# A change to a kernel

A Trainium2 kernel in raw Bass. Each change is traced through the code before it is run; then its result is given, and at the end why.

## The inputs

From the reference program:

~~~python
D_MODEL = 1024
BATCH = 1
SEQ = 256
DEPTH = 2
CHUNK = 64
N_MIXERS = 2
MIX_WIDTH = D_MODEL // 2
SGU_CHUNK = 128
SGU_HEADS = 4
SGU_HEAD_DIM = MIX_WIDTH // SGU_HEADS
CONV_WIDTH = 3
N_MEM = 256
XA_HEADS = 4
XA_HEAD_DIM = MIX_WIDTH // XA_HEADS
N_EXPERTS = 16
N_GROUPS = 4
GROUP_SIZE = N_EXPERTS // N_GROUPS
TOP_K = 2
D_EXPERT = D_MODEL // 2
N_A = (DEPTH + 1) // 2
N_B = DEPTH // 2
ALPHA = (2 * DEPTH) ** 0.25
BETA = (8 * DEPTH) ** -0.25
LN_EPS = 1e-5
H_A = 8
NOPE = 64
ROPE_D = 32
V_A = 64
Q_LORA = 256
KV_LORA = 128
W_A = H_A * V_A
H_B = 8
HD_B = 64
W_B = H_B * HD_B
H_C = 8
HD_C = 64
W_C = H_C * HD_C
DECAY_LORA = 64
AAA_LORA = 64
MV_LORA = 32
SHIFT_COLS = 3 * W_C + DECAY_LORA + AAA_LORA
ROPE_THETA = 10000.0
Q_BLOCK = 128
RWKV_DECAY_SCALE = 0.606531
GN_EPS = 64e-5
EPS = 1e-6
NEG_INF = -1e30
IN_SIZES = (Q_LORA, KV_LORA, ROPE_D, W_A,
            W_B, W_B, W_B, H_B, W_B,
            SHIFT_COLS, W_C,
            3 * D_MODEL)
IN_COLS = sum(IN_SIZES)
def setup_inputs(seed=0):
    out = dict(first_inputs(seed))
    for name, value in second_inputs(seed + 1).items():
        if name != "x":
            out[name + "_2"] = value
    return out
def setup_inputs(seed=0):
    import zlib
    import numpy as np
    out = dict(_drawn_inputs(seed))
    spreads = {}
    factors = {'sgu_ln_g': 3.352,
     'sgu_b': 2.82,
     'mla_qa_g_2': 8.0,
     'mla_kva_g_2': 8.0,
     'mla_q_g_2': 8.0,
     'mla_knope_g_2': 8.0,
     'mla_krope_g_2': 8.0,
     'fox_q_g_2': 8.0,
     'fox_k_g_2': 8.0,
     'rwkv_k_k_2': 4.502,
     'rwkv_lnx_g_2': 6.327,
     'rwkv_lnx_b_2': 6.379}
    for name, (base, spread) in spreads.items():
        noise = np.random.default_rng([zlib.crc32(name.encode()), seed]).standard_normal(out[name].shape)
        drawn = base * np.exp(spread * noise) if base else spread * noise
        out[name] = __import__('jax').numpy.asarray(drawn.astype(out[name].dtype))
    for name, factor in factors.items():
        out[name] = (out[name] * factor).astype(out[name].dtype)
    return out
~~~

## The kernel

This version passes the check below. Parts that the changes do not touch are left out, as marked.

~~~python
import concourse.bass as bass
from concourse import mybir
from contextlib import ExitStack
P = 128
T = 256
TT = T // P
D = 1024
KD = D // P
MIX = 512
KM = MIX // P
NHX = 4
XSCALE = P ** -0.5
NE, NG, GS = 16, 4, 4
F = 512
DEPTH = 2
ALPHA = (2 * DEPTH) ** 0.25
LN_EPS, RMS_EPS, GN_EPS = 1e-5, 1e-6, 64e-5
NH = 8
HC = 64
NOPE, ROPE, QK = 64, 32, 96
HALF = ROPE // 2
FOXK = 66
LAT = 416
CH = 64
DECAY = -0.606531
# ... lines 26 to 33 stand in the diff
C_ID, C_STRICT, C_INCL, C_BLOCK, C_TRI, C_ONES, C_ALPHA, C_LEV = [P * n for n in range(8)]
LEVELS = 6
C_CAUSAL = C_LEV + LEVELS * P
C_SCAN = C_CAUSAL + 3 * P
C_SGU = C_SCAN + 4 * P
C_COS = C_SGU + P
# ... lines 40 to 46 stand in the diff
W0, A0, KK, KA, RK, V0 = range(6)
R_SGUG, R_SGUB, R_SGUBIAS, R_RB = 0, MIX, 2 * MIX, 3 * MIX
NROWA = R_RB + NE
ROWS = {}
NROWS = 0
for _name, _n in (("norm", D), ("qa", 256), ("kva", 128), ("q", QK), ("kn", NOPE), ("kr", ROPE), ("fq", HC),
                  ("fk", HC), ("bf", NH), ("lg", MIX), ("lb", MIX)):
    ROWS[_name] = (NROWS, _n)
    NROWS += _n
def two_blocks(nc, x0, x0T, memT0, sguT, wfirst0, wfirst1, wmoe, wsecond, wff, lora, rw, consts, colp, rowa, lnrows, rows2, out):
# ... lines 57 to 59 left out
    AX = mybir.AxisListType.X
    MUL, ADD, SUB, MAX, MIN = ALU.mult, ALU.add, ALU.subtract, ALU.max, ALU.min
    ctx = ExitStack()
    with ctx:
        def sb(name, n):
            return ctx.enter_context(nc.sbuf_tensor(name, [P, n], f32))[:, :]
        semaphores = {}
        def sem(name):
            if name not in semaphores:
                semaphores[name] = ctx.enter_context(nc.semaphore(name))
            return semaphores[name]
        def v3(ap, a):
            return ap.rearrange("p (a b) -> p a b", a=a)
        def v4(ap, a, b):
            return ap.rearrange("p (a b c) -> p a b c", a=a, b=b)
        ring = sb("ring", RING * SLOT)
# ... lines 76 to 87 stand in the diff
            def __init__(self, at=0):
                self.at = at
            def __call__(self, *shape):
                n = 1
                for s in shape:
                    n *= s
                ap = arena[:, self.at:self.at + n]
                self.at += n
                assert self.at <= ARENA, self.at
                if len(shape) == 2:
                    return v3(ap, shape[0])
                if len(shape) == 3:
                    return v4(ap, shape[0], shape[1])
                return ap
        def bc(ap, *shape):
            return ap.to_broadcast(list(shape))
        def mat(c):
            return cst[:, c:c + P]
        def mat4(c):
            return bc(mat(c).unsqueeze(1), P, 4, P)
        ident = mat(C_ID)
        def per_channel(ap, n):
            return bc(ap.unsqueeze(2), P, ap.shape[1], n)
        def per_column(ap, n):
            return bc(ap.unsqueeze(1), P, n, ap.shape[1])
        S_BN, S_MV, S_VAR, S_RSTD = small[:, 0:24], small[:, 24:28], small[:, 28:60], small[:, 60:92]
        S_MX, S_NM, S_SUM, S_RS = small[:, 92:108], small[:, 108:124], small[:, 124:140], small[:, 140:156]
# ... lines 115 to 136 stand in the diff
        rlT, klT, vlT = sh[:, 0:4, :], sh[:, 4:8, :], sh[:, 8:12, :]
        lora_sb = c2(1152)
        wup, vdown, vup = lora_sb[:, 0:512], v3(lora_sb[:, 512:640], 4), lora_sb[:, 640:1152]
        wff_sb = c2(KD, NH)
        oT = c2(4, T)
        vfirst = c2(4, T)
        merged = y_nat
        base2 = c2.at
        ca = Carve(base2)
# ... lines 146 to 169 left out
        def flat2(ap):
            return ap.rearrange("p a b -> p (a b)")
# ... lines 172 to 187 left out
        bank_full = [sem(f"bank_full{b}") for b in range(8)]
        bank_free = [sem(f"bank_free{b}") for b in range(8)]
        dve_step, act_step = sem("dve_step"), sem("act_step")
# ... lines 191 to 194 left out
            def next(self, name):
                self.seen[name] = self.seen.get(name, 0) + 1
                return self.seen[name]
            def sends(self, s):
                first = 1 if s in bank_free else 0
                self.sent[s.name] = self.sent.get(s.name, first) + 1
                self.last, self.value = s, self.sent[s.name]
                return 1
        class TensorCounts(Counts):
# ... lines 204 to 209 left out
            def reuse(self, b):
                self.uses[b] += 1
                return self.uses[b]
            def used(self, b):
                return self.uses[b] + 1
            def close(self):
                if self.open:
# ... lines 217 to 223 stand in the diff
            def load(src, width):
                nonlocal n
                if n >= RING:
                    sp.wait_ge(sem("ring_free"), n - RING + 1)
                s = n % RING
                sp.dma_start(ring[:, s * SLOT:s * SLOT + width], src).then_inc(sem(f"ring_full{s}"), 16)
                n += 1
            sp.dma_start(x_nat, x0).then_inc(sem("x_loaded"), 16)
            for i in range(DEPTH):
                at = 0
# ... lines 234 to 246 stand in the diff
                    load(wsecond[l, :, at:at + width], width)
                    at += width
            sp.wait_ge(sem("x_ready"), 2 * DEPTH + DEPTH)
            sp.dma_start(out, x_nat).then_inc(sem("out_stored"), 16)
            sp.wait_ge(sem("out_stored"), 16)
        @block.gpsimd
        def _(pool):
            pool.dma_start(cst, consts).then_inc(sem("cst_loaded"), 16)
            pool.dma_start(xT, x0T).then_inc(sem("xT_loaded"), 16)
            pool.dma_start(memT, memT0).then_inc(sem("memT_loaded"), 16)
            pool.dma_start(col, colp).then_inc(sem("par_loaded"), 16)
# ... lines 258 to 267 stand in the diff
                pool.dma_start(lora_sb, lora[l, :, :]).then_inc(sem("lora_loaded"), 16)
                pool.dma_start(wff_sb, wff[l, :, :, :]).then_inc(sem("lora_loaded"), 16)
        @block.tensor
        def _(pe_eng):
            pe = TensorCounts()
            def mark(ins, full):
                if full is not None:
                    ins.then_inc(bank_full[full], 1)
                elif pe.pending:
                    pe.pending -= 1
                    ins.then_inc(sem("ring_free"), 1)
            def mm(o, lhsT, rhs, start=True, stop=True, full=None, loose=False):
                mark(nc.tensor.matmul(o, lhsT, rhs, start=start, stop=stop, skip_group_check=loose), full)
            def tr(o, i, full=None):
                mark(nc.tensor.transpose(o, i, ident), full)
# ... lines 283 to 288 left out
            def transpose_tokens(src):
                for g, b in enumerate((0, 5, 1, 6)):
                    tt, half = g // 2, g % 2
                    pe_eng.wait_ge(bank_free[b], pe.reuse(b))
# ... lines 293 to 322 left out
            for i in range(DEPTH):
# ... lines 324 to 358 left out
                for h in range(NHX):
                    pe_eng.wait_ge(sem("p_ready"), pe.next("p_ready"))
                    b = 5 + h % 3
                    pe_eng.wait_ge(bank_free[b], pe.reuse(b))
# ... lines 363 to 368 left out
                    pe_eng.wait_ge(bank_free[4], pe.reuse(4))
# ... lines 370 to 383 left out
                transpose_tokens(x_nat)
                if i == 0:
                    pe_eng.wait_ge(sem("par_loaded"), 64)
                pe_eng.wait_ge(bank_free[5], pe.reuse(5))
                bank = banks[5]
                for tt in range(TT):
# ... lines 390 to 451 stand in the diff
                    for g in range(4):
                        tt, hg = g // 2, g % 2
                        pe_eng.wait_ge(bank_free[bs[g]], pe.reuse(bs[g]))
                        bank = banks[bs[g]]
                        for h in range(4):
                            tr(bank[0:kdim, h * P:(h + 1) * P], src[:, tt, hg * 4 + h, 0:kdim], full=bs[g] if h == 3 else None)
# ... lines 458 to 464 left out
            def scores(kdim):
                for h in range(NH):
                    b = h % NDB
                    pe_eng.wait_ge(bank_free[b], pe.reuse(b))
# ... lines 469 to 471 left out
            def apply(vn):
                for h in range(NH):
# ... lines 474 to 476 left out
                    pe_eng.wait_ge(bank_free[b], pe.reuse(b))
# ... lines 478 to 715 left out
        def _(act_eng):
            act = Counts()
            act.shifts = 0
            def copy_out(o, b, bank_ap, func=ACT.Copy):
                act_eng.wait_ge(bank_full[b], act.next(("full", b)))
                nc.scalar.activation(o, bank_ap, func).then_inc(bank_free[b], act.sends(bank_free[b]))
# ... lines 722 to 729 left out
            for i in range(DEPTH):
# ... lines 731 to 734 left out
                if i == 0:
# ... lines 736 to 738 left out
                    act_eng.wait_ge(bank_full[5], act.next(("full", 5)))
                    nc.scalar.activation(vv[:, 1, :], banks[5][:, :], ACT.Gelu).then_inc(bank_free[5], act.sends(bank_free[5]))
                    act_eng.wait_ge(act.last, act.value)
                    nc.scalar.activation(S_MARK[:, 0:1], vv[:, 1, 0:1], ACT.Copy).then_inc(sem("gelu_done"), act.sends(sem("gelu_done")))
                    roots(2)
                else:
# ... lines 745 to 748 left out
                    act_eng.wait_ge(act.last, act.value)
                    nc.scalar.activation(S_MARK[:, 0:1], cgT[:, 3, 0:1], ACT.Copy).then_inc(sem("gelu_done"), act.sends(sem("gelu_done")))
                for h in range(NHX):
                    act_eng.wait_ge(sem("max_ready"), act.next("max_ready"))
                    for tt in range(TT):
                        ins = nc.scalar.activation(xsc[:, h, tt, :], xsc[:, h, tt, :], ACT.Exp, bias=S_NM[:, h * TT + tt:h * TT + tt + 1],
                                                   scale=XSCALE, accum_out=S_SUM[:, h * TT + tt:h * TT + tt + 1])
                    ins.then_inc(sem("exp_done"), act.sends(sem("exp_done")))
                for h in range(NHX):
                    b = 5 + h % 3
                    copy_out(xPT[:, h, :, :], b, v3(banks[b][:, :], 2))
                roots(2)
                turned_x()
                act_eng.wait_ge(bank_full[5], act.next(("full", 5)))
# ... lines 763 to 778 stand in the diff
                    act_shift(5 + m, 2)
            def act_shift(b, tiles):
                if act.shifts:
                    act_eng.wait_ge(sem("shift_done"), act.next("shift_done"))
                act.shifts += 1
                act_eng.wait_ge(bank_full[b], act.next(("full", b)))
                nc.scalar.activation(pcol[:, 0:tiles, 1:T + 1], v3(banks[b][:, 0:tiles * T], tiles), ACT.Copy).then_inc(bank_free[b], act.sends(bank_free[b]))
                act_eng.wait_ge(act.last, act.value)
                nc.scalar.activation(S_MARK[:, 0:1], pcol[:, tiles - 1, T:T + 1], ACT.Copy).then_inc(sem("shift_in"), act.sends(sem("shift_in")))
# ... lines 788 to 794 left out
            def softmax():
                for half in range(2):
                    act_eng.wait_ge(sem("max_ready"), act.next("max_ready"))
                    for h in range(4):
                        for tt in range(TT):
                            at = half * 8 + tt * 4 + h
                            span = Pm[:, half * 4 + h, 0:P] if tt == 0 else Pm[:, half * 4 + h, P:3 * P]
                            ins = nc.scalar.activation(span, span, ACT.Exp, bias=S_NM[:, at:at + 1], accum_out=S_SUM[:, at:at + 1])
                    ins.then_inc(sem("exp_done"), act.sends(sem("exp_done")))
# ... lines 804 to 877 left out
        def _(dve_eng):
# ... lines 879 to 882 left out
            def copy_out(o, b, bank_ap):
                dve_eng.wait_ge(bank_full[b], dve.next(("full", b)))
                v.tensor_copy(o, bank_ap).then_inc(bank_free[b], dve.sends(bank_free[b]))
# ... lines 886 to 919 left out
            for i in range(DEPTH):
# ... lines 921 to 970 left out
                for n in range(2):
                    for tt in range(TT):
                        b = n + 2 * tt
                        dve_eng.wait_ge(bank_full[b], dve.next(("full", b)))
                        v.scalar_tensor_tensor(y_nat[:, tt, n * 512:(n + 1) * 512], x_nat[:, tt, n * 512:(n + 1) * 512], ALPHA,
                                                        banks[b][:, :], MUL, ADD).then_inc(bank_free[b], dve.sends(bank_free[b]))
# ... lines 977 to 982 left out
                v.tensor_tensor(v3(S_SEL, TT), v3(S_SC, TT), per_column(rowa_sb[:, R_RB:R_RB + NE], TT), ADD).then_inc(dve_step, dve.sends(dve_step))
                dve_eng.wait_ge(dve.last, dve.value)
                pairs = v3(S_BIG[:, 0:48], TT * NG)
                v.tensor_tensor(pairs[:, :, 0:3], sel4[:, :, 1:4], bc(sel4[:, :, 0:1], P, TT * NG, 3), ADD).then_inc(dve_step, dve.sends(dve_step))
                v.tensor_tensor(pairs[:, :, 3:5], sel4[:, :, 2:4], bc(sel4[:, :, 1:2], P, TT * NG, 2), ADD).then_inc(dve_step, dve.sends(dve_step))
                v.tensor_tensor(pairs[:, :, 5:6], sel4[:, :, 3:4], sel4[:, :, 2:3], ADD).then_inc(dve_step, dve.sends(dve_step))
                dve_eng.wait_ge(dve.last, dve.value)
                v.tensor_reduce(S_GSC, pairs, AX, MAX).then_inc(dve_step, dve.sends(dve_step))
                dve_eng.wait_ge(dve.last, dve.value)
                def ranks(vals, a, dst):
                    other = bc(vals.unsqueeze(2), P, a, GS, GS)
                    own = bc(vals.unsqueeze(3), P, a, GS, GS)
                    n = a * GS * GS
                    gt, eq = S_BIG[:, 0:n], S_BIG2[:, 0:n]
                    v.tensor_tensor(v4(gt, a, GS), other, own, ALU.is_gt).then_inc(dve_step, dve.sends(dve_step))
                    v.tensor_tensor(v4(eq, a, GS), other, own, ALU.is_equal).then_inc(dve_step, dve.sends(dve_step))
                    dve_eng.wait_ge(dve.last, dve.value)
                    v.tensor_tensor(v3(eq, a), v3(eq, a), per_column(cst[:, C_TIE:C_TIE + GS * GS], a), MUL).then_inc(dve_step, dve.sends(dve_step))
                    dve_eng.wait_ge(dve.last, dve.value)
                    v.tensor_tensor(gt, gt, eq, ADD).then_inc(dve_step, dve.sends(dve_step))
                    dve_eng.wait_ge(dve.last, dve.value)
# ... lines 1004 to 1034 stand in the diff
            dve_eng.wait_ge(dve.last, dve.value)
            def squares(src, a, n, dst):
                s = v3(sq[:, 0:a * n], a)
                v.tensor_tensor(s, src, src, MUL).then_inc(dve_step, dve.sends(dve_step))
                dve_eng.wait_ge(dve.last, dve.value)
                v.tensor_reduce(dst, s, AX, ADD).then_inc(dve_step, dve.sends(dve_step))
            def mean_eps(at, n, width, eps, last):
                ins = v.tensor_scalar(S_VAR[:, at:at + n], S_VAR[:, at:at + n], 1.0 / width, eps, MUL, ADD)
                if last:
                    ins.then_inc(sem("var_ready"), dve.sends(sem("var_ready")))
                else:
                    ins.then_inc(dve_step, dve.sends(dve_step))
            def scaled(view, r, gain, a, n):
                v.tensor_tensor(view, view, per_channel(r, n), MUL).then_inc(dve_step, dve.sends(dve_step))
                dve_eng.wait_ge(dve.last, dve.value)
                v.tensor_tensor(view, view, per_column(gain, a), MUL).then_inc(dve_step, dve.sends(dve_step))
# ... lines 1051 to 1068 left out
            def shift(l, first, tiles):
# ... lines 1070 to 1072 left out
                for m in range(tiles):
                    mu = 12 + l * CP_LAYER + first + m
                    ins = v.scalar_tensor_tensor(sh[:, first + m, :], dcol[:, m, :], col[:, mu:mu + 1], pcol[:, m, 1:T + 1], MUL, ADD)
# ... lines 1076 to 1082 left out
            def softmax(scale):
                for half in range(2):
# ... lines 1085 to 1089 left out
                    hs, at = slice(4 * half, 4 * half + 4), 8 * half
# ... lines 1091 to 1094 left out
            def normalise():
                for half in range(2):
                    hs, at = slice(4 * half, 4 * half + 4), 8 * half
# ... lines 1098 to 1106 left out
            def merge(first):
                dve_eng.wait_ge(sem("sgm_ready"), dve.next("sgm_ready"))
                for n in range(2):
                    for tt in range(TT):
                        b = n + 2 * tt
                        dve_eng.wait_ge(bank_full[b], dve.next(("full", b)))
                        half = slice(n * 512, (n + 1) * 512)
# ... lines 1114 to 1118 left out
            for l in range(DEPTH):
# ... lines 1120 to 1126 left out
                for tt in range(TT):
                    ins = v.scalar_tensor_tensor(y_nat[:, tt, :], x_nat[:, tt, :], S_RSTD[:, tt:tt + 1], rowv("norm"), MUL, MUL)
# ... lines 1129 to 1243 left out
                for tt in range(TT):
# ... lines 1245 to 1331 left out
                    for c in chunks:
                        g = 2 * tt + c
                        if g:
                            shape = [64, 4, 2, HC]
# ... lines 1336 to 1379 left out
                for n in range(2):
                    for tt in range(TT):
                        b = n + 2 * tt
                        dve_eng.wait_ge(bank_full[b], dve.next(("full", b)))
                        half = slice(n * 512, (n + 1) * 512)
                        v.tensor_tensor(x_nat[:, tt, half], x_nat[:, tt, half], banks[b][:, :], ADD).then_inc(bank_free[b], dve.sends(bank_free[b]))
                dve_eng.wait_ge(dve.last, dve.value)
                v.tensor_copy(S_BIG[:, 0:1], x_nat[:, 1, D - 1:D]).then_inc(sem("x_ready"), dve.sends(sem("x_ready")))
def constants():
# ... lines 1389 to 1405 left out
    c[:, C_SCAN:C_SCAN + 4 * P] = np.arange(4 * P)[None, :] % CH != 0
    c[:, C_SGU:C_SGU + P] = t // CH >= i // CH
    inv = np.float32(10000.0) ** (-np.arange(0, ROPE, 2, dtype=np.float32) / ROPE)
    ang = np.arange(T, dtype=np.float32)[:, None] * inv[None, :].astype(np.float32)
    for at, f in ((C_COS, np.cos), (C_SIN, np.sin)):
        c[:, at:at + TT * HALF] = f(ang).reshape(TT, P, HALF).transpose(1, 0, 2).reshape(P, -1)
    for j in range(4):
        for m in range(2):
# ... lines 1414 to 1419 stand in the diff
    import concourse.bacc as bacc
    from concourse import mybir
    from concourse.bass_utils import run_bass_kernel_spmd
    a = {k: np.asarray(v) for k, v in inputs.items()}
    def tiles(w):
        k, n = w.shape
        return w.reshape(k // P, P, n).transpose(1, 0, 2).reshape(P, -1)
    def cut(w, edges):
        return [tiles(w[:, lo:hi]) for lo, hi in zip(edges[:-1], edges[1:])]
    def chan(w):
        return w.reshape(-1, P).T
    def cat(parts):
        return np.ascontiguousarray(np.concatenate(parts, axis=1))
# ... lines 1433 to 1443 stand in the diff
    colp = [a["conv_w"][0].reshape(3, 4, P).transpose(2, 1, 0).reshape(P, 12)]
    for l in range(DEPTH):
        w = a["w_in_2"][l]
        def c(lo, n=MIX):
# ... lines 1448 to 1452 left out
        assert [p.shape[1] for p in parts] == LOADS_SECOND
# ... lines 1454 to 1482 left out
~~~

## The check

Each version is built for the chip and then run in the instruction-level simulator with its race detector on. The run must end, and the outputs must be finite and agree with the reference within bounds. A version can fail by a data race, a semaphore race, a deadlock, NaN or inf, wrong values, a read of memory that it has not written, or a refusal by the build. The simulator fills memory that was never written with NaN and refuses most reads of bytes that still belong to an earlier tile. The race detector takes semaphore waits and drains, with what follows from them, as order. Queue order serves between TensorE's matmuls and transposes, except in the row-tile case below; on another engine it does not order a compute instruction's write after an earlier compute instruction's read, whatever the distance. It also counts as data races, when nothing orders them, two engines on one PSUM bank and 32-partition quadrant, reads included; two matmuls from different row tiles of one tiling mode into one bank and quadrant; and two Pool instructions in which different Q7 cores both read or both write the same 16 partitions, the cores being counted from each operand's start partition. A wait on an engine's compute instruction covers its earlier compute instructions. Most reads of SBUF or PSUM bytes last written under another tensor's name are refused, padding included.

## Change 1, to the kernel above

~~~diff
--- before.py
+++ after.py
@@ -26,8 +26,10 @@
 SLOT = 4096
 RING = 4
 PER_EXPERT = 3
-PAIRS = NE * TT + 1
-EPB = 4
+HSIGS = NE + 1
+GSIGS = NG + 1
+GROUP_SLOTS = (("gate", 0), ("up", 0), ("gate", 1), ("up", 1), ("down", 0), ("gate", 2), ("up", 2), ("down", 1),
+               ("gate", 3), ("up", 3), ("down", 2), ("down", 3))
 NDB = 5
 LOADS_FIRST = [[SLOT] * 7, [SLOT] * 8]
 LOADS_SECOND = ([KD * LAT, SLOT, 1536, 1024, SLOT, SLOT, SLOT, SLOT, SLOT, SLOT, SLOT, KD * P] + [SLOT] * 12)
@@ -40,7 +42,8 @@
 C_SIN = C_COS + TT * HALF
 C_SEL = C_SIN + TT * HALF
 C_TIE = C_SEL + 4 * NH
-NCONST = C_TIE + GS * GS
+C_IOTA = C_TIE + GS * GS
+NCONST = C_IOTA + T
 CP_CONV = 0
 CP_LAYER = 13 + 6 * 4
 NCOLP = 12 + DEPTH * CP_LAYER
@@ -76,12 +79,14 @@
         cst = sb("cst", NCONST)
         col = sb("col", NCOLP)
         x_nat = v3(sb("x_nat", TT * D), TT)
-        y_nat = v3(sb("y_nat", TT * D), TT)
-        xT = v3(sb("xT", KD * T), KD)
+        wide = sb("wide", SLOT)
+        y_nat = v3(wide[:, 0:TT * D], TT)
+        xT = v3(wide[:, TT * D:SLOT], KD)
+        spill_w = wide
         rows = sb("rows", NROWS)
         rwt = v3(sb("rwt", KD * NE), KD)
         small = sb("small", 640)
-        ARENA = 24200
+        ARENA = 23950
         arena = sb("arena", ARENA)
         banks = [ctx.enter_context(nc.psum_tensor(f"bank{b}", [P, 512], f32)) for b in range(8)]
         class Carve:
@@ -115,22 +120,34 @@
         S_SC, S_SEL, S_COMB = small[:, 160:192], small[:, 192:224], small[:, 224:256]
         S_GSC, S_GRANK, S_RANK = small[:, 256:264], small[:, 264:272], small[:, 272:304]
         S_BIG, S_BIG2 = small[:, 304:432], small[:, 432:560]
+        S_KEY, S_C4, S_CG, S_CNT = small[:, 560:568], small[:, 568:576], small[:, 576:592], small[:, 592:596]
+        S_CGS, S_KMAX = small[:, 596:600], small[:, 604:606]
+        spill_info = ctx.enter_context(nc.sbuf_tensor("spill_info", [P, 2], mybir.dt.int32))[:, :]
         S_MARK = small[:, 600:604]
         c1 = Carve()
         memT = c1(KD, T)
-        qT, kT = c1(4, T), c1(4, T)
-        vmem = c1(TT, MIX)
+        rowa_sb = c1(NROWA)
+        kT, vmem = c1(4, T), c1(TT, MIX)
+        base1 = c1.at
+        qT = c1(4, T)
         catT = c1(KD, T)
         uT = c1(4, T)
         vv = c1(TT, MIX)
         cgT, tmpT = c1(4, T), c1(4, T)
         hpad = c1(4, T + 2)
         sgw = c1(4, P)
-        rowa_sb = c1(NROWA)
         xsc, xPT = c1(NHX, TT, T), c1(NHX, TT, T)
-        sg, hh = c1(TT, F), c1(TT, F)
-        hT = c1(TT, KM, P)
         bgT = uT
+        ce = Carve(base1)
+        xg = ce(NG, KD, P)
+        og = ce(NG, D)
+        og_spill = ce(D)
+        pick = ce(TT, NG, P)
+        put = ce(TT, NG, P)
+        put_spill = ce(TT, P)
+        sg, hh = ce(F), ce(F)
+        hT = ce(2, KM, P)
+        xg_now = ce(KD, P)
         c2 = Carve()
         gates = c2(2, 4, T)
         sh = c2(13, T)
@@ -217,7 +234,7 @@
                     self.pending += 1
                     self.open = False
         block = ctx.enter_context(nc.Block())
-        per_body = EPB * PER_EXPERT
+        per_body = GS * PER_EXPERT
         @block.sync
         def _(sp):
             n = 0
@@ -234,13 +251,21 @@
                 for width in LOADS_FIRST[i]:
                     load((wfirst0, wfirst1)[i][:, at:at + width], width)
                     at += width
-                with sp.Fori(0, NE // EPB) as j:
+                with sp.Fori(0, NG) as j:
                     for s in range(per_body):
                         sp.wait_ge(sem("ring_free"), j * per_body + (n + s - RING + 1))
                         r = (n + s) % RING
                         sp.dma_start(ring[:, r * SLOT:(r + 1) * SLOT],
                                      wmoe[i, j, s, :, :]).then_inc(sem(f"ring_full{r}"), 16)
                 n += NE * PER_EXPERT
+                sp.wait_ge(sem("spill_known"), i + 1)
+                spilt = sp.value_load(spill_info[0:1, 0:1], min_val=0, max_val=NG)
+                group = sp.value_load(spill_info[0:1, 1:2], min_val=0, max_val=NG - 1)
+                with sp.If(spilt > 0):
+                    for s in range(per_body):
+                        if s:
+                            sp.wait_ge(sem(f"spill{i}_ring_free"), s)
+                        sp.dma_start(spill_w, wmoe[i, bass.ds(group, 1), s, :, :]).then_inc(sem(f"spill{i}_ring_full"), 16)
             for l in range(DEPTH):
                 at = 0
                 for width in LOADS_SECOND:
@@ -258,10 +283,16 @@
             pool.dma_start(sgw, sguT).then_inc(sem("par_loaded"), 16)
             pool.dma_start(rowa_sb, rowa[0, :].partition_broadcast(P)).then_inc(sem("par_loaded"), 16)
             pool.dma_start(rwt, rw).then_inc(sem("par_loaded"), 16)
+            xg_flat, now_flat = xg.rearrange("p g k t -> p (g k t)"), xg_now.rearrange("p k t -> p (k t)")
             for n in range(2 * DEPTH):
                 if n:
                     pool.wait_ge(sem("x_ready"), n)
                 pool.dma_start(rows[:, 0:2 * D], lnrows[n, :].partition_broadcast(P)).then_inc(sem("rows_loaded"), 16)
+                if n % 2 == 0:
+                    with pool.Fori(0, NG) as j:
+                        pool.wait_ge(sem("h_ready"), j * GS + (HSIGS * (n // 2) + 1))
+                        pool.wait_ge(sem("silu_done"), j * GS + (HSIGS * (n // 2) + 1))
+                        nc.gpsimd.tensor_copy(now_flat, xg_flat[:, bass.ds(j * (KD * P), KD * P)]).then_inc(sem("tokens_ready"), 1)
             for l in range(DEPTH):
                 pool.wait_ge(sem("x_ready"), 2 * DEPTH + l)
                 pool.dma_start(rows, rows2[l, :].partition_broadcast(P)).then_inc(sem("rows_loaded"), 16)
@@ -390,62 +421,131 @@
                     for k in range(KD):
                         mm(bank[:, tt * NE:(tt + 1) * NE], xT[:, k, tt * P:(tt + 1) * P], rwt[:, k, :],
                            start=k == 0, stop=k == KD - 1, full=5 if tt and k == KD - 1 else None)
+                pe_eng.wait_ge(sem("group_ready"), pe.next("group_ready"))
+                pe_eng.wait_ge(bank_free[0], pe.reuse(0))
+                bank = banks[0]
+                chosen = [S_GRANK[:, tt * NG:(tt + 1) * NG] for tt in range(TT)]
+                mm(bank[:, 0:NG], mat(C_TRI), chosen[0])
+                for at, second in ((NG, C_TRI), (2 * NG, C_ONES)):
+                    mm(bank[:, at:at + NG], mat(C_ONES), chosen[0], stop=False)
+                    mm(bank[:, at:at + NG], mat(second), chosen[1], start=False, full=0 if at > NG else None)
+                pe_eng.wait_ge(sem("slots_ready"), pe.next("slots_ready"))
+                for k, b in enumerate((0, 5, 1, 6, 2, 7, 3, 5)):
+                    pe_eng.wait_ge(bank_free[b], pe.reuse(b))
+                    for tt in range(TT):
+                        mm(banks[b][:, :], x_nat[:, tt, k * P:(k + 1) * P], pick[:, tt, :, :], start=tt == 0, stop=tt == 1,
+                           full=b if tt else None)
+                for tt in range(TT):
+                    b = 6 + tt
+                    pe_eng.wait_ge(bank_free[b], pe.reuse(b))
+                    for g in range(NG):
+                        tr(banks[b][:, g * P:(g + 1) * P], pick[:, tt, g, :], full=b if g == NG - 1 else None)
+                pe_eng.wait_ge(sem("comb_ready"), pe.next("comb_ready"))
+                pe_eng.wait_ge(bank_free[4], pe.reuse(4))
+                for g in range(NG):
+                    for tt in range(TT):
+                        mm(banks[4][:, g * GS:(g + 1) * GS], pick[:, tt, g, :], S_C4[:, tt * GS:(tt + 1) * GS],
+                           start=tt == 0, stop=tt == 1, full=4 if tt and g == NG - 1 else None)
+                pe_eng.wait_ge(sem("spill_known"), i + 1)
+                spilt = pe_eng.value_load(spill_info[0:1, 0:1], min_val=0, max_val=NG)
                 for b in range(8):
                     pe_eng.wait_ge(bank_free[b], pe.used(b))
-                for b in range(4):
-                    pe_eng.wait_ge(bank_free[b], pe.reuse(b))
-                    mm(banks[b][:, :], mat(C_ALPHA), x_nat[:, b // 2, (b % 2) * 512:(b % 2 + 1) * 512], stop=False, loose=True)
                 base = pe.slots
-                with pe_eng.Fori(0, NE // EPB) as j:
-                    def expert_slot(s, kt):
+                def group_products(kind, j, layer, slot_ready):
+                    one = j * GS + (HSIGS * layer + 1)
+                    turned = j * GS + NE * layer
+                    def gate(e):
+                        w = slot_ready(GROUP_SLOTS.index(("gate", e)), KD)
+                        if e == 0:
+                            pe_eng.wait_ge(sem(kind + "tokens_ready"), j + (NG * layer + 1))
+                        pe_eng.wait_ge(sem(kind + "silu_done"), one + e)
+                        for k in range(KD):
+                            ins = nc.tensor.matmul(banks[5][:, :], xg_now[:, k, :], w[:, k, :], start=k == 0, stop=k == KD - 1)
+                            if e == 1 and k == 0:
+                                ins.then_inc(sem(kind + "ring_free"), 1)
+                        ins.then_inc(sem(kind + "gate_full"), 1)
+                    def up(e):
+                        w = slot_ready(GROUP_SLOTS.index(("up", e)), KD)
+                        pe_eng.wait_ge(sem(kind + "h_ready"), one + e)
+                        for k in range(KD):
+                            ins = nc.tensor.matmul(banks[4][:, :], xg_now[:, k, :], w[:, k, :], start=k == 0, stop=k == KD - 1)
+                            if e == 0 and k == 0:
+                                ins.then_inc(sem(kind + "ring_free"), 1)
+                        ins.then_inc(sem(kind + "up_full"), 1)
+                    def turn(e):
+                        pe_eng.wait_ge(sem(kind + "h_ready"), one + (e + 1))
+                        for k in range(KM):
+                            ins = nc.tensor.transpose(banks[6][:, k * P:(k + 1) * P], hh[:, k * P:(k + 1) * P], ident)
+                            if e < GS - 1 and k == 0:
+                                ins.then_inc(sem(kind + "ring_free"), 1)
+                        ins.then_inc(sem(kind + "hT_full"), 1)
+                    def down(e, n):
+                        if n == 0:
+                            down.w = slot_ready(GROUP_SLOTS.index(("down", e)), KM)
+                            pe_eng.wait_ge(sem(kind + "hT_ready"), turned + (e + 1))
+                        if e == 0:
+                            if n == 0:
+                                pe_eng.wait_ge(sem(kind + "og0_ready"), j + (GSIGS * layer + 1))
+                            else:
+                                pe_eng.wait_ge(sem(kind + "og1_ready"), j + (GSIGS * layer + 1))
+                        for k in range(KM):
+                            ins = nc.tensor.matmul(banks[(7, 3)[n]][:, :], hT[:, e % 2, k, :], down.w[:, k, n * 512:(n + 1) * 512],
+                                                   start=e == 0 and k == 0, stop=e == GS - 1 and k == KM - 1)
+                            if n == 0 and k == 0 and e < GS - 1:
+                                ins.then_inc(sem(kind + "ring_free"), 1)
+                        if n == 1:
+                            ins.then_inc(sem(kind + "ring_free"), 1)
+                        elif e == GS - 1:
+                            ins.then_inc(sem(kind + "down_full"), 1)
+                    gate(0)
+                    up(0)
+                    for e in range(1, GS):
+                        gate(e)
+                        turn(e - 1)
+                        up(e)
+                        down(e - 1, 0)
+                        if e == GS - 1:
+                            turn(e)
+                        down(e - 1, 1)
+                    down(GS - 1, 0)
+                    down(GS - 1, 1)
+                with pe_eng.Fori(0, NG) as j:
+                    def ring_slot(s, kt):
                         n = base + s
                         pe_eng.wait_ge(sem(f"ring_full{n % RING}"), j * (16 * per_body // RING) + 16 * (n // RING + 1))
                         return v3(ring[:, (n % RING) * SLOT:(n % RING + 1) * SLOT], kt)
-                    for e in range(EPB):
-                        pair = j * (EPB * TT) + (PAIRS * i + 1 + TT * e)
-                        def gate(tt):
-                            pe_eng.wait_ge(sem("silu_done"), pair + tt)
-                            for k in range(KD):
-                                ins = nc.tensor.matmul(banks[5][:, :], xT[:, k, tt * P:(tt + 1) * P], wg[:, k, :],
-                                                       start=k == 0, stop=k == KD - 1)
-                            ins.then_inc(sem("gate_full"), 1)
-                        def up(tt):
-                            pe_eng.wait_ge(sem("h_ready"), pair + tt)
-                            for k in range(KD):
-                                ins = nc.tensor.matmul(banks[4][:, :], xT[:, k, tt * P:(tt + 1) * P], wu[:, k, :],
-                                                       start=k == 0, stop=k == KD - 1)
-                            ins.then_inc(sem("up_full"), 1)
-                        def turn(tt):
-                            pe_eng.wait_ge(sem("h_ready"), pair + (tt + 1))
-                            for k in range(KM):
-                                ins = nc.tensor.transpose(banks[6 + tt][:, k * P:(k + 1) * P], hh[:, tt, k * P:(k + 1) * P], ident)
-                                if k == 0 and tt == 0:
-                                    ins.then_inc(sem("ring_free"), 1)
-                            ins.then_inc(sem("hT_full"), 1)
-                        def down(tt, n):
-                            if n == 0:
-                                pe_eng.wait_ge(sem("hT_ready"), pair + (tt - i))
-                            for k in range(KM):
-                                ins = nc.tensor.matmul(banks[2 * tt + n][:, :], hT[:, tt, k, :], wd[:, k, n * 512:(n + 1) * 512],
-                                                       start=False, stop=True, skip_group_check=True)
-                                if tt == 0 and n == 0 and k == 0:
-                                    ins.then_inc(sem("ring_free"), 1)
-                            if tt == 1 and n == 1:
-                                ins.then_inc(sem("ring_free"), 1)
-                        wg = expert_slot(3 * e, KD)
-                        gate(0)
-                        wu = expert_slot(3 * e + 1, KD)
-                        up(0)
-                        gate(1)
-                        turn(0)
-                        up(1)
-                        wd = expert_slot(3 * e + 2, KM)
-                        down(0, 0)
-                        turn(1)
-                        down(0, 1)
-                        down(1, 0)
-                        down(1, 1)
+                    group_products("", j, i, ring_slot)
                 pe.slots += NE * PER_EXPERT
+                with pe_eng.If(spilt > 0):
+                    kind = f"spill{i}_"
+                    pe_eng.wait_ge(sem(kind + "slots_ready"), 1)
+                    for k in range(KD):
+                        for tt in range(TT):
+                            nc.tensor.matmul(banks[4 + k // 4][:, (k % 4) * P:(k % 4 + 1) * P], x_nat[:, tt, k * P:(k + 1) * P],
+                                             pick[:, tt, 0, :], start=tt == 0, stop=tt == 1)
+                    for tt in range(TT):
+                        nc.tensor.matmul(banks[6][:, 0:GS], pick[:, tt, 0, :], S_C4[:, tt * GS:(tt + 1) * GS], start=tt == 0, stop=tt == 1)
+                    for tt in range(TT):
+                        ins = nc.tensor.transpose(banks[7][:, tt * P:(tt + 1) * P], pick[:, tt, 0, :], ident)
+                    ins.then_inc(sem(kind + "gathered"), 1)
+                    def spill_slot(s, kt):
+                        pe_eng.wait_ge(sem(f"spill{i}_ring_full"), 16 * (s + 1))
+                        return v3(spill_w, kt)
+                    group_products(kind, 0, 0, spill_slot)
+                    pe_eng.wait_ge(sem(kind + "og0_ready"), 2)
+                    pe_eng.wait_ge(sem(kind + "og1_ready"), 2)
+                pe_eng.wait_ge(sem("og0_ready"), GSIGS * (i + 1))
+                pe_eng.wait_ge(sem("og1_ready"), GSIGS * (i + 1))
+                for b in range(4):
+                    pe_eng.wait_ge(bank_free[b], pe.reuse(b))
+                    for g in range(NG - 1):
+                        mm(banks[b][:, :], put[:, b // 2, g, :], og[:, g, (b % 2) * 512:(b % 2 + 1) * 512], start=g == 0, stop=False, loose=True)
+                with pe_eng.If(spilt > 0):
+                    for b in range(4):
+                        nc.tensor.matmul(banks[b][:, :], put_spill[:, b // 2, :], og_spill[:, (b % 2) * 512:(b % 2 + 1) * 512],
+                                         start=False, stop=False, skip_group_check=True)
+                for b in range(4):
+                    mm(banks[b][:, :], put[:, b // 2, NG - 1, :], og[:, NG - 1, (b % 2) * 512:(b % 2 + 1) * 512], start=False, full=b, loose=True)
             def turn_qk(kdim):
                 pe_eng.wait_ge(sem("qk_ready"), pe.next("qk_ready"))
                 for src, bs in ((qn, (0, 1, 5, 6)), (kn, (2, 3, 7, 5))):
@@ -763,16 +863,43 @@
                 nc.scalar.activation(S_SC, banks[5][:, 0:TT * NE], ACT.Sigmoid).then_inc(bank_free[5], act.sends(bank_free[5]))
                 act_eng.wait_ge(act.last, act.value)
                 nc.scalar.activation(S_MARK[:, 1:2], S_SC[:, 0:1], ACT.Copy).then_inc(sem("scores_ready"), act.sends(sem("scores_ready")))
+                for k, b in ((1, 5), (3, 6), (5, 7), (7, 5)):
+                    copy_out(xg[:, :, k, :], b, v3(banks[b][:, :], NG))
+                for tt in range(TT):
+                    copy_out(put[:, tt, :, :], 6 + tt, v3(banks[6 + tt][:, :], NG))
+                act_eng.wait_ge(sem("spill_known"), i + 1)
+                spilt = act_eng.value_load(spill_info[0:1, 0:1], min_val=0, max_val=NG)
                 nc.scalar.activation(S_MARK[:, 2:3], S_SC[:, 0:1], ACT.Silu).then_inc(sem("silu_done"), 1)
-                with act_eng.Fori(0, NE // EPB) as j:
-                    for e in range(EPB):
-                        pair = j * (EPB * TT) + (NE * TT * i + TT * e)
-                        for tt in range(TT):
-                            act_eng.wait_ge(sem("gate_full"), pair + (tt + 1))
-                            nc.scalar.activation(sg[:, tt, :], banks[5][:, :], ACT.Silu).then_inc(sem("silu_done"), 1)
-                        for tt in range(TT):
-                            act_eng.wait_ge(sem("hT_full"), pair + (tt + 1))
-                            nc.scalar.activation(hT[:, tt, :, :], v3(banks[6 + tt][:, :], KM), ACT.Copy).then_inc(sem("hT_ready"), 1)
+                nc.scalar.activation(S_MARK[:, 3:4], S_SC[:, 0:1], ACT.Copy).then_inc(sem("og0_ready"), 1)
+                def group_gates(kind, j, layer, sums):
+                    before = j * GS + NE * layer
+                    def silu(e):
+                        act_eng.wait_ge(sem(kind + "gate_full"), before + (e + 1))
+                        act_eng.wait_ge(sem(kind + "h_ready"), before + (layer + 1 + e))
+                        nc.scalar.activation(sg, banks[5][:, :], ACT.Silu).then_inc(sem(kind + "silu_done"), 1)
+                    def turned(e):
+                        act_eng.wait_ge(sem(kind + "hT_full"), before + (e + 1))
+                        nc.scalar.activation(hT[:, e % 2, :, :], v3(banks[6][:, :], KM), ACT.Copy).then_inc(sem(kind + "hT_ready"), 1)
+                    silu(0)
+                    for e in range(1, GS):
+                        silu(e)
+                        turned(e - 1)
+                    turned(GS - 1)
+                    act_eng.wait_ge(sem(kind + "down_full"), j + (NG * layer + 1))
+                    nc.scalar.activation(sums, banks[7][:, :], ACT.Copy).then_inc(sem(kind + "og0_ready"), 1)
+                og_flat = flat2(og)
+                with act_eng.Fori(0, NG) as j:
+                    group_gates("", j, i, og_flat[:, bass.ds(j * D, 512)])
+                with act_eng.If(spilt > 0):
+                    kind = f"spill{i}_"
+                    act_eng.wait_ge(sem(kind + "gathered"), 1)
+                    for half in range(2):
+                        nc.scalar.activation(xg_now[:, 4 * half:4 * half + 4, :], v3(banks[4 + half][:, :], 4), ACT.Copy).then_inc(sem(kind + "copied"), 1)
+                    nc.scalar.activation(S_CGS, banks[6][:, 0:GS], ACT.Copy).then_inc(sem(kind + "copied"), 1)
+                    nc.scalar.activation(S_MARK[:, 2:3], S_SC[:, 0:1], ACT.Silu).then_inc(sem(kind + "silu_done"), 1)
+                    nc.scalar.activation(S_MARK[:, 3:4], S_SC[:, 0:1], ACT.Copy).then_inc(sem(kind + "og0_ready"), 1)
+                    nc.scalar.activation(put_spill, v3(banks[7][:, 0:T], TT), ACT.Copy).then_inc(sem(kind + "tokens_ready"), 1)
+                    group_gates(kind, 0, 0, og_spill[:, 0:512])
                 roots(2)
             def shifted_in(n):
                 for m in range(2):
@@ -1004,31 +1131,68 @@
                     v.tensor_reduce(dst, v3(gt, a * GS), AX, ADD).then_inc(dve_step, dve.sends(dve_step))
                     dve_eng.wait_ge(dve.last, dve.value)
                 ranks(v3(S_GSC, TT), TT, S_GRANK)
+                v.tensor_scalar(S_GRANK, S_GRANK, 0.5, None, ALU.is_lt).then_inc(sem("group_ready"), dve.sends(sem("group_ready")))
                 ranks(sel4, TT * NG, S_RANK)
-                v.tensor_scalar(S_GRANK, S_GRANK, 0.5, None, ALU.is_lt).then_inc(dve_step, dve.sends(dve_step))
                 v.tensor_scalar(S_RANK, S_RANK, 1.5, None, ALU.is_lt).then_inc(dve_step, dve.sends(dve_step))
-                dve_eng.wait_ge(dve.last, dve.value)
+                dve_eng.wait_ge(bank_full[0], dve.next(("full", 0)))
+                v.tensor_tensor(S_KEY, banks[0][:, 0:TT * NG], S_GRANK, MUL).then_inc(dve_step, dve.sends(dve_step))
+                v.tensor_scalar(S_CNT, banks[0][:, TT * NG:TT * NG + NG], P + 0.5, None, ALU.is_gt).then_inc(bank_free[0], dve.sends(bank_free[0]))
+                dve_eng.wait_ge(dve.last, dve.value)
+                v.tensor_tensor(pick.rearrange("p a g t -> p (a g) t"), per_column(cst[:, C_IOTA:C_IOTA + P], TT * NG), per_channel(S_KEY, P),
+                                ALU.is_equal).then_inc(sem("slots_ready"), dve.sends(sem("slots_ready")))
                 v.tensor_tensor(v3(S_RANK, TT * NG), v3(S_RANK, TT * NG), per_channel(S_GRANK, GS), MUL).then_inc(dve_step, dve.sends(dve_step))
                 dve_eng.wait_ge(dve.last, dve.value)
                 v.tensor_tensor(S_COMB, S_SC, S_RANK, MUL).then_inc(dve_step, dve.sends(dve_step))
                 dve_eng.wait_ge(dve.last, dve.value)
-                v.tensor_reduce(S_RS[:, 0:TT], v3(S_COMB, TT), AX, ADD).then_inc(dve_step, dve.sends(dve_step))
+                v.tensor_reduce(v3(S_C4, TT), v4(S_COMB, TT, NG).rearrange("p a g e -> p a e g"), AX, ADD).then_inc(dve_step, dve.sends(dve_step))
+                dve_eng.wait_ge(dve.last, dve.value)
+                v.tensor_reduce(S_RS[:, 0:TT], v3(S_C4, TT), AX, ADD).then_inc(dve_step, dve.sends(dve_step))
                 dve_eng.wait_ge(dve.last, dve.value)
                 v.reciprocal(S_RS[:, 0:TT], S_RS[:, 0:TT]).then_inc(dve_step, dve.sends(dve_step))
                 dve_eng.wait_ge(dve.last, dve.value)
-                v.tensor_tensor(v3(S_COMB, TT), v3(S_COMB, TT), per_channel(S_RS[:, 0:TT], NE), MUL).then_inc(sem("h_ready"), 1)
-                dve_eng.wait_ge(sem("h_ready"), PAIRS * i + 1)
-                with dve_eng.Fori(0, NE // EPB) as j:
-                    for e in range(EPB):
-                        for tt in range(TT):
-                            pair = j * (EPB * TT) + (NE * TT * i + TT * e + tt + 1)
-                            dve_eng.wait_ge(sem("up_full"), pair)
-                            dve_eng.wait_ge(sem("silu_done"), pair + (i + 1))
-                            v.scalar_tensor_tensor(hh[:, tt, :], banks[4][:, :], S_COMB[:, bass.ds(j * EPB + (tt * NE + e), 1)], sg[:, tt, :],
-                                                   MUL, MUL).then_inc(sem("h_ready"), 1)
-                dve_eng.wait_ge(sem("ring_free"), sum(len(LOADS_FIRST[k]) for k in range(i + 1)) + NE * PER_EXPERT * (i + 1))
+                v.tensor_tensor(v3(S_C4, TT), v3(S_C4, TT), per_channel(S_RS[:, 0:TT], GS), MUL).then_inc(sem("comb_ready"), dve.sends(sem("comb_ready")))
+                v.tensor_tensor(S_CNT, S_CNT, cst[:, C_IOTA:C_IOTA + NG], MUL).then_inc(dve_step, dve.sends(dve_step))
+                dve_eng.wait_ge(dve.last, dve.value)
+                v.tensor_reduce(S_CNT[:, 0:1], S_CNT, AX, ADD).then_inc(dve_step, dve.sends(dve_step))
+                dve_eng.wait_ge(dve.last, dve.value)
+                v.tensor_copy(spill_info[:, 0:1], S_CNT[:, 0:1]).then_inc(dve_step, dve.sends(dve_step))
+                v.tensor_scalar(S_CNT[:, 1:2], S_CNT[:, 0:1], -1.0, 0.0, ADD, MAX).then_inc(dve_step, dve.sends(dve_step))
+                dve_eng.wait_ge(dve.last, dve.value)
+                v.tensor_copy(spill_info[:, 1:2], S_CNT[:, 1:2]).then_inc(sem("spill_known"), dve.sends(sem("spill_known")))
+                for k, b in ((0, 0), (2, 1), (4, 2), (6, 3)):
+                    copy_out(xg[:, :, k, :], b, v3(banks[b][:, :], NG))
+                copy_out(S_CG, 4, banks[4][:, 0:NE])
+                dve_eng.wait_ge(dve.last, dve.value)
+                v.tensor_copy(S_BIG[:, 0:1], S_CG[:, 0:1]).then_inc(sem("h_ready"), 1)
+                v.tensor_copy(S_BIG[:, 0:1], S_CG[:, 0:1]).then_inc(sem("og1_ready"), 1)
+                dve_eng.wait_ge(sem("spill_known"), i + 1)
+                spilt = dve_eng.value_load(spill_info[0:1, 0:1], min_val=0, max_val=NG)
+                def group_sums(kind, j, layer, used, weight, sums):
+                    before = j * GS + NE * layer
+                    for e in range(GS):
+                        dve_eng.wait_ge(sem(kind + "up_full"), before + (e + 1))
+                        dve_eng.wait_ge(sem(kind + "silu_done"), before + (layer + 2 + e))
+                        v.scalar_tensor_tensor(hh, banks[4][:, :], weight(e), sg, MUL, MUL).then_inc(sem(kind + "h_ready"), 1)
+                    dve_eng.wait_ge(sem(kind + "ring_free"), j * per_body + used)
+                    v.tensor_copy(sums, banks[3][:, :]).then_inc(sem(kind + "og1_ready"), 1)
+                slots_before = sum(len(LOADS_FIRST[k]) for k in range(i + 1)) + NE * PER_EXPERT * i
+                og_flat = flat2(og)
+                with dve_eng.Fori(0, NG) as j:
+                    group_sums("", j, i, slots_before + per_body, lambda e: S_CG[:, bass.ds(j * GS + e, 1)], og_flat[:, bass.ds(j * D + 512, 512)])
+                with dve_eng.If(spilt > 0):
+                    kind = f"spill{i}_"
+                    v.tensor_reduce(S_KMAX, v3(S_KEY, TT), AX, MAX).then_inc(sem(kind + "places"), 1)
+                    dve_eng.wait_ge(sem(kind + "places"), 1)
+                    v.tensor_tensor(pick[:, :, 0, :], per_column(cst[:, C_IOTA + P:C_IOTA + T], TT), per_channel(S_KMAX, P),
+                                    ALU.is_equal).then_inc(sem(kind + "slots_ready"), 1)
+                    v.tensor_copy(S_BIG[:, 0:1], S_KEY[:, 0:1]).then_inc(sem(kind + "h_ready"), 1)
+                    v.tensor_copy(S_BIG[:, 0:1], S_KEY[:, 0:1]).then_inc(sem(kind + "og1_ready"), 1)
+                    dve_eng.wait_ge(sem(kind + "copied"), 3)
+                    group_sums(kind, 0, 0, per_body, lambda e: S_CGS[:, e:e + 1], og_spill[:, 512:D])
                 for b in range(4):
-                    v.tensor_copy(y_nat[:, b // 2, (b % 2) * 512:(b % 2 + 1) * 512], banks[b][:, :]).then_inc(bank_free[b], dve.sends(bank_free[b]))
+                    half = slice((b % 2) * 512, (b % 2 + 1) * 512)
+                    dve_eng.wait_ge(bank_full[b], dve.next(("full", b)))
+                    v.scalar_tensor_tensor(y_nat[:, b // 2, half], x_nat[:, b // 2, half], ALPHA, banks[b][:, :], MUL, ADD).then_inc(bank_free[b], dve.sends(bank_free[b]))
                 dve_eng.wait_ge(dve.last, dve.value)
                 dve_eng.wait_ge(sem("rows_loaded"), 16 * (2 * i + 2))
                 layer_norm(y_nat, x_nat, rows[:, 0:D], rows[:, D:2 * D], "x_ready")
@@ -1414,6 +1578,7 @@
             c[64 * m:64 * m + 64, C_SEL + j * NH + 2 * j + m] = 1
     own, other = np.arange(GS)[:, None], np.arange(GS)[None, :]
     c[:, C_TIE:C_TIE + GS * GS] = (other < own).reshape(1, -1)
+    c[:, C_IOTA:C_IOTA + T] = np.arange(1, T + 1)[None, :]
     return c
 def kernel(**inputs):
     import numpy as np
@@ -1433,11 +1598,10 @@
     halves, half3, half4 = (0, 512, 1024), (0, 512, 1024, 1536), (0, 512, 1024, 1536, 2048)
     first = [cat(cut(a["w_kv"][i], halves) + cut(w, e) + cut(a["w_out"][i], halves))
              for i, (w, e) in enumerate(((a["w_in_a"][0], half3), (a["w_in_b"][0], half4)))]
-    moe = np.empty((DEPTH, NE, PER_EXPERT, P, SLOT), np.float32)
-    for s, name, k in ((0, "w_gate", KD), (1, "w_up", KD), (2, "w_down", KM)):
-        w = a[name]
-        moe[:, :, s] = w.reshape(DEPTH, NE, k, P, w.shape[-1]).transpose(0, 1, 3, 2, 4).reshape(DEPTH, NE, P, SLOT)
-    moe = moe.reshape(DEPTH, NE // EPB, EPB * PER_EXPERT, P, SLOT)
+    moe = np.empty((DEPTH, NG, GS * PER_EXPERT, P, SLOT), np.float32)
+    for s, (name, e) in enumerate(GROUP_SLOTS):
+        w = a["w_" + name][:, e::GS]
+        moe[:, :, s] = w.reshape(DEPTH, NG, -1, P, w.shape[-1]).transpose(0, 1, 3, 2, 4).reshape(DEPTH, NG, P, SLOT)
     at = np.cumsum([0, LAT, MIX, MIX, MIX, MIX, NH, MIX, MIX, MIX, MIX, 128, MIX])
     c_lat, c_ga, c_fq, c_fk, c_fv, c_ff, c_gb, c_r, c_k, c_v, c_wa, c_gc, c_mg = at
     second, ff, lora, cols, rows2 = [], [], [], [], []
~~~

### Trace

1. Hunks in diff order.
 - Constants: `HSIGS`=17, `GSIGS`=5, and the 12-entry `GROUP_SLOTS`; `C_IOTA` adds 256 columns to `cst`.
 - Buffers: `wide` holds `y_nat` and `xT`, and is also `spill_w`. `ARENA` becomes 23950, `spill_info` is int32 [P,2], and `ce` overlays the arena from `base1`.
 - Sync: four trips of 12 loads, then an `If` with 12 loads into `spill_w`.
 - Pool: copies `xg` to `xg_now` per group.
 - PE: slot counts in bank 0, gather in banks 0,5,1,6,2,7,3,5, transposes in 6 and 7, weights in 4, the group loop, the spill, then scatter into 0-3.
 - ACT and DVE: matching copies, SiLU, products and sums; ALPHA moves to DVE.
 - Host: repacked `moe` and the iota constant.

2. Space. `cst` is 2800+256=3056 words. The sum is 16384+3056+86+2048+4096+2760+128+640+23950+2 = 53150 words = 212600 bytes, under the limit of about 212,800. `base1` = 2048+1552+1024+1024 = 5648. The `ce` carve adds 4096+4096+1024+1024+1024+256+512+512+1024+1024 = 14592 and ends at 20240, under 23950. The top of `c2` is left out.

3. Does `ce` overwrite something still needed? `og` covers base1+4096..8192, where `hpad` (7168..8200) lies. `xg` covers `qT`, `catT` and `uT`. The SGU weights at 8200..8712 lie under `og_spill`, which only the spill writes. `rowa_sb`, needed in both layers, sits below `base1`, as do `kT` and `vmem`. Where the borders of `hpad` are cleared is left out; no verdict rests on it.

4. Slot numbers. `mm(bank[:, 0:NG], mat(C_TRI), chosen[0])` gives positions in the first half. The second half adds `C_ONES` on chosen[0] to `C_TRI` on chosen[1]. Columns 8..11 hold totals. Each accumulation closes before the next start clears the bank's bits, so no partial sum is lost. Keys match iota 1..128 if `C_TRI` is inclusive; its fill is left out. A token has one group, so at most one total exceeds 128.

5. Shapes. The gather lhsT is x_nat [tokens, channels] and the rhs is `pick` [tokens, 4, 128], 512 columns in one bank. The transpose of `pick` gives `put` [slots, tokens], the right lhsT for the scatter. `S_C4` reduces over groups, leaving [P,2,4]; the bank 4 products give [slots, 4] per group. Empty slots have zero columns, hence finite zero rows.

6. Bank consumers. k=0,2,4,6 go to banks 0,1,2,3 and DVE; k=1,3,5,7 go to 5,6,7,5 and ACT. The second use of bank 5 waits for ACT's first copy, which is earlier in ACT's queue. DVE makes `comb_ready` before its xg copies, and PE waits for it only after the gather. No cycle.

7. Ring counts in one main group. Signals: up0→1 (slot 0 free), gate1→2, turn0→3, down0 n=0→4, down0 n=1→5, turn1→6, down1→7,8, turn2→9, down2→10,11, down3→12. Each follows the last reader of the slot it frees; matmuls complete in program order. Slot s needs ring_free ≥ s-3 with four buffers, which is always reached. DVE's `slots_before + per_body` is 19 on trip 0 and 55 on trip 3; in layer 1, 75 first. These agree with 7+12 and 15+48+12.

8. SiLU and product counts. Layer 0: gate e of trip j waits silu_done ≥ 4j+1+e, so 1 first, 10 at j=2 e=1, 16 at the last. Layer 1 starts at 18 = 17+1. ACT waits h_ready ≥ 4j+17·layer+1+e before it overwrites `sg`; DVE waits one more silu_done. `up` likewise waits for the prior product in bank 4. Bank 6: turn(e) comes after down(e-1,0), whose hT_ready wait covers ACT's read. `hT[e%2]`: turn(2) follows down(0,1).

9. Could Pool overwrite `xg_now` early? At j=1 it waits for h_ready 5 and silu_done 5. These follow up(3) and gate(3), the last readers; PE then waits `tokens_ready` 2. Layer 1 starts at 18 and 5.

10. Sums. Banks 7 and 3 restart only after og0/og1_ready ≥ j+5·layer+1. `down_full` is raised on the last matmul into bank 7; ring_free 12j+used covers bank 3. PE waits 5(i+1) for both before the scatter, which also releases these banks for layer 1.

11. `spill_known` is raised after both int32 copies; SP, PE, ACT and DVE each wait i+1 before `value_load`. Layer 1's rewrite comes after work fed by all four. For an idle spill, `xT` and `y_nat` stay untouched.

12. Two DVE marks write `S_BIG[:, 0:1]` back to back with no wait. Both take the same value from `S_CG`, no read of that word lies between them, and they share one in-order engine. ACT's twin marks use columns 2 and 3. Whether the detector counts two writes of one engine is not settled by its printed description; this stays a risk.

13. Spill, if a group exceeds 128. SP loads s=0, then waits `spill{i}_ring_free` ≥ 1. The first such increment is on up(0), k=0, but up(0) first waits `spill{i}_ring_full` ≥ 32, the load of s=1. That is a cycle: SP waits on PE and PE on SP. Any spilling run hangs.

14. Is the branch entered? It takes more than 128 of 256 tokens choosing one of four groups in some layer. An even split is 64. The factors printed for the inputs touch neither router weights nor router bias; their draws are left out. Half the tokens in one group looks unlikely.

15. Ranking: the spill cycle is certain only on a skewed routing; the double mark and the unseen `hpad` clearing are smaller risks. On the likely path every count closes. The riskiest new access there is Pool's rewrite of `xg_now`, closed by its waits on `h_ready` and `silu_done`. The forecast is a pass, with deadlock as the main alternative.

Verdict before the run: it passes the check (chance of passing: 66 in 100).

### Result

The version failed with a data race.

~~~text
RaceCondition: Single-core race (core 0)
WRITE(small) without proper synchronization with prior op WRITE(small) which is DVE instruction #106, but this WRITE is only synchronized with DVE instructions through #105.
Prior Instruction I-6694 : DVE TensorCopy wait:S[bank_free4]>=6 out=[dt.float32@small_set+304:[[640, 128], [1, 1]]] in=[dt.float32@small_set+576:[[640, 128], [1, 1]]]  update:S[h_ready]++1
Current Instruction I-6695 : DVE TensorCopy out=[dt.float32@small_set+304:[[640, 128], [1, 1]]] in=[dt.float32@small_set+576:[[640, 128], [1, 1]]]  update:S[og1_ready]++1
~~~

## Why change 1 failed

Another version passed the same check. Against the failing version:

~~~diff
--- before.py
+++ after.py
@@ -1164,7 +1164,7 @@
                 copy_out(S_CG, 4, banks[4][:, 0:NE])
                 dve_eng.wait_ge(dve.last, dve.value)
                 v.tensor_copy(S_BIG[:, 0:1], S_CG[:, 0:1]).then_inc(sem("h_ready"), 1)
-                v.tensor_copy(S_BIG[:, 0:1], S_CG[:, 0:1]).then_inc(sem("og1_ready"), 1)
+                v.tensor_copy(S_BIG2[:, 0:1], S_CG[:, 0:1]).then_inc(sem("og1_ready"), 1)
                 dve_eng.wait_ge(sem("spill_known"), i + 1)
                 spilt = dve_eng.value_load(spill_info[0:1, 0:1], min_val=0, max_val=NG)
                 def group_sums(kind, j, layer, used, weight, sums):
@@ -1186,7 +1186,7 @@
                     v.tensor_tensor(pick[:, :, 0, :], per_column(cst[:, C_IOTA + P:C_IOTA + T], TT), per_channel(S_KMAX, P),
                                     ALU.is_equal).then_inc(sem(kind + "slots_ready"), 1)
                     v.tensor_copy(S_BIG[:, 0:1], S_KEY[:, 0:1]).then_inc(sem(kind + "h_ready"), 1)
-                    v.tensor_copy(S_BIG[:, 0:1], S_KEY[:, 0:1]).then_inc(sem(kind + "og1_ready"), 1)
+                    v.tensor_copy(S_BIG2[:, 0:1], S_KEY[:, 0:1]).then_inc(sem(kind + "og1_ready"), 1)
                     dve_eng.wait_ge(sem(kind + "copied"), 3)
                     group_sums(kind, 0, 0, per_body, lambda e: S_CGS[:, e:e + 1], og_spill[:, 512:D])
                 for b in range(4):
~~~

The message names two neighbouring DVE instructions, both printed as `v.tensor_copy(S_BIG[:, 0:1], S_CG[:, 0:1])`. The first, I-6694, raises `h_ready`; the second, I-6695, raises `og1_ready`. `S_BIG` starts at `small[:, 304]`, the `small_set+304` of the message, and `S_CG` at 576.

The `dve_eng.wait_ge(dve.last, dve.value)` above them covers the copy into `S_CG`, hence "through #105". The first mark is #106, and nothing waits on it before the second writes the same word. The deciding rule is the checker's: waits and drains give order, while queue order serves between TensorE instructions. The message confirms that it applies to two DVE writes.

Hunk 1 sends the second mark to `S_BIG2[:, 0:1]`, a word at 432, so the two writes no longer overlap. This removes the overlap rather than hiding it. Earlier writes of `S_BIG2` lie before the wait. Hunk 2 does the same for the twin pair inside `If(spilt > 0)`; the message does not name that pair, and no printed result shows it running.

By the code a chip is not harmed by this pair. Both write the same value, `S_CG` is complete, and the printed code does not read that word before rewriting it. Each mark raises its own semaphore in either order, so only the checker objects.

The trace in hindsight. Step 12 reached the failing lines but argued from the wrong ground, though what it says of them is true: "Both take the same value from `S_CG` ... and they share one in-order engine." That answers whether values go wrong, not whether the checker sees an order. Between compute instructions its rules let queue order serve only for TensorE, and no wait stands between the marks. Step 12 called this unsettled, and step 15 ranked it a smaller risk although the pair runs on every schedule. The printed contrast was at hand: ACT's twin marks use `S_MARK[:, 2:3]` and `S_MARK[:, 3:4]`, and DVE's `ranks` puts waits between its dependent steps.

The recounts of steps 2, 3, 7 and 8 hold: 53150 words, `ce` ending at 20240, `ring_free` at 12 a group, thresholds 19, 55 and 75.

Step 13's cycle also holds on the printed code: SP waits for `spill{i}_ring_free` ≥ 1 before loading s=1, while `up(0)`, the first to raise it, first needs 32. The passing version still has it. Its pass suggests the branch was not entered; the hang itself was not run.

To carry over. When a change adds marker instructions on VectorE just to raise semaphores, check that neighbouring markers write different words or have a wait or an explicit drain between them: the checker counts two unsynchronised writes of one word as a race even when engine and value are the same.
